# A change to a kernel

A Trainium2 kernel in raw Bass. Each change is traced through the code before it is run; then its result is given, and at the end why.

## The inputs

From the reference program:

~~~python
D_MODEL = 1024
BATCH = 1
SEQ = 256
DEPTH = 2
DEC_BATCH = 8
DEC_SEQ = 4
PAST_LEN = 256
PAGE_SIZE = 128
HEAD_DIM = 64
H_A = 8
H_B = 8
KV_B = 2
G_B = H_B // KV_B
H_IDX = 8
D_IDX = 64
MOBA_BLOCK = 256
MOBA_TOPK = 3
DSA_TOPK = 256
NUM_BUCKETS = 32
MAX_DISTANCE = 128
D_CONV = D_MODEL
CONV_W = 3
N_GROUPS = 4
EXPERTS_PER_GROUP = 8
N_EXPERTS = N_GROUPS * EXPERTS_PER_GROUP
EXPERT_TOPK = 2
D_EXPERT = D_MODEL // 2
EXPERT_ROWS = 128
MOBA_Q_CHUNK = 32
DSA_Q_CHUNK = 128
LN_EPS = 1e-5
N_ATTN_LAYERS = (DEPTH + 1) // 2
N_CONV_LAYERS = DEPTH // 2
ATTN_COLS = (H_A * HEAD_DIM, H_A * HEAD_DIM, H_A * HEAD_DIM,
             H_B * HEAD_DIM, KV_B * HEAD_DIM, KV_B * HEAD_DIM,
             H_IDX * D_IDX, D_IDX, H_IDX)
ATTN_SPLITS = tuple(int(s) for s in np.cumsum(ATTN_COLS)[:-1])
ATTN_IN = sum(ATTN_COLS)
ATTN_OUT = (H_A + H_B) * HEAD_DIM
kernel_name = 'hybrid_moba_dsa_shortconv_hmoe_step'
F32 = jnp.float32
~~~

The reference program's inputs, by name, type and shape:

~~~text
x_prompt: float32 [1, 256, 1024]
x_sample: float32 [8, 4, 1024]
cache_k_a: float32 [1, 20, 128, 8, 64]
cache_v_a: float32 [1, 20, 128, 8, 64]
cache_k_b: float32 [1, 20, 128, 2, 64]
cache_v_b: float32 [1, 20, 128, 2, 64]
cache_k_idx: float32 [1, 20, 128, 64]
state_conv: float32 [1, 8, 2, 1024]
page_table: int32 [8, 2]
rel_bias: float32 [32, 16]
w_attn_in: float32 [1, 1024, 2888]
w_attn_out: float32 [1, 1024, 1024]
w_conv_in: float32 [1, 1024, 3072]
conv_w: float32 [1, 3, 1024]
w_conv_out: float32 [1, 1024, 1024]
w_router_group: float32 [2, 1024, 4]
b_router_group: float32 [2, 4]
w_router_expert: float32 [2, 1024, 32]
b_router_expert: float32 [2, 32]
w_exp_gate: float32 [2, 32, 1024, 512]
w_exp_up: float32 [2, 32, 1024, 512]
w_exp_down: float32 [2, 32, 512, 1024]
ln_g: float32 [2, 2, 1024]
ln_b: float32 [2, 2, 1024]
~~~

## The kernel

This version passes the check below. Parts that the changes do not touch are left out, as marked.

~~~python
import math
from contextlib import ExitStack
import numpy as np
import concourse.bass as bass
from concourse import mybir
F32 = mybir.dt.float32
I32 = mybir.dt.int32
U32 = mybir.dt.uint32
ALU = mybir.AluOpType
ACT = mybir.ActivationFunctionType
AX = mybir.AxisListType
D = 1024
DC = D // 128
SEQ = 256
DEC_B, DEC_T = 8, 4
NS = DEC_B * DEC_T
NTOK = SEQ + NS
TILES = [(0, 128), (128, 128), (256, NS)]
STEPS = (0, 2, 1)
# ... lines 20 to 22 left out
PAST, PAGE = 256, 128
N_PAGES = PAST // PAGE
NK_S = PAST + DEC_T
HD, HA, HB, KVB, HI = 64, 8, 8, 2, 8
HEADS = HA + HB
TOPK_P = 64
TOPK_S = 65
ROUNDS_P = TOPK_P // 8
ROUNDS_S = -(-TOPK_S // 8)
PADS_S = ROUNDS_S * 8 - TOPK_S
IDX_SCALE = 1.0 / math.sqrt(64 * HI)
QK_SCALE = 1.0 / math.sqrt(HD)
# ... lines 35 to 43 left out
QA, KA, QB, KB, QI, KI, KBS = 0, 4, 8, 12, 13, 17, 18
PROJ = ([(0, 128 * c, 128, QI + c, None, None) for c in range(4)]
# ... lines 46 to 51 left out
P_KI, P_IDX, P_VA, P_KB, P_END = 5, 8, 18, 24, 27
P_MOBA = 19
PROJ_END = [sum(1 for p in PROJ if p[0] <= k) for k in range(len(W_BLOCKS))]
C_ID, C_TRI, C_ONE, C_IOTA, C_STAY = 0, 128, 256, 384, 512
# ... lines 56 to 86 left out
def build_in(nc, t, ctx):
# ... lines 88 to 104 left out
    SLOT = 3 * DC * FE
# ... lines 106 to 109 left out
    X = common(3, D)
    XT = common(DC, NTOK)
# ... lines 112 to 129 left out
    WOUT, V, KTOK = slot0(DC, D), slot0(3, 648), slot0(3, 704)
    att = region(S0 + SLOT, TOTAL)
    WIN = [att(DC, 512) for _ in range(3)]
    att_rest = region(S0 + 2 * SLOT, TOTAL)
    QKVT, BM = att_rest(19, NTOK), att_rest(17, 256)
    PB, COMB = att_rest(5, 256), att_rest(4, 256)
    YT = XT
    sample = region(S0 + SLOT, S0 + SLOT + 3 * 4096)
# ... lines 138 to 145 stand in the diff
    work = region(WORK, S0)
    PTB, SELM, ACC, RELU = work(2, 2, 128), work(2, 256), work(2, 256), work(4, 256)
    YA = RELU
    SBIAS, SMASK, PS4, SCS = work(2, NK_S), work(NK_S), work(4, NK_S), work(NK_S + PADS_S)
    AC = work(C_END - C_STAY)
    TAB, RB = work(TABLE_W), work(17)
    MX, SUM, RIN = work(32), work(32), work(32)
    SMX, SSUM, SRIN, MX8, WVT, WV, WM, PGT, PN = work(4), work(4), work(4), work(8), work(8), work(2), work(2, 32), work(16), work(4, 32)
    REP, PAT, HM, NEW, OH = (AC[:, a - C_STAY:b - C_STAY] for a, b in (
# ... lines 155 to 170 left out
    bank = [ctx.enter_context(nc.psum_tensor(f"bank{i}", [128, 512], F32)) for i in range(8)]
    SHIFTS = 16
# ... lines 173 to 178 left out
    ld_const, ld_x, ld_small, ld_rb, ld_ln, ld_pt, ld_wout = (sem("ld_" + n) for n in ("const", "x", "small", "rb", "ln", "pt", "wout"))
# ... lines 180 to 183 left out
    xT_psum, xT_evac, proj_psum, proj_evac = (sem(n) for n in ("xT_psum", "xT_evac", "proj_psum", "proj_evac"))
    ktok_psum, ktok_evac = sem("ktok_psum"), sem("ktok_evac")
    idx_psum, idx_relu, idx_acc, sel_ready, comb_ready = (sem(n) for n in ("idx_psum", "idx_relu", "idx_acc", "sel_ready", "comb_ready"))
    att_S, att_scored, att_exp, att_p, att_T, att_Tevac, att_O, att_Oevac = (
        sem("att_" + n) for n in ("S", "scored", "exp", "p", "T", "Tevac", "O", "Oevac"))
    ld_k = [sem(f"ld_k{k}") for k in range(3)]
    ld_v, ld_v_pool = sem("ld_v"), sem("ld_v_pool")
    kt_psum, kt_evac, k_new, q_zero, q_cut, smp_S, smp_Sevac, smp_relu = (
        sem(n) for n in ("kt_psum", "kt_evac", "k_new", "q_zero", "q_cut", "smp_S", "smp_Sevac", "smp_relu"))
    w_psum, w_mat, sc_psum, sc_mask, rep_psum = (sem(n) for n in ("w_psum", "w_mat", "sc_psum", "sc_mask", "rep_psum"))
    smp_scored, smp_exp, smp_p, smp_T, smp_Tevac, smp_O, smp_cut, smp_yT, smp_y = (
        sem("smp_" + n) for n in ("scored", "exp", "p", "T", "Tevac", "O", "cut", "yT", "y"))
# ... lines 196 to 210 left out
    more = [{n: sem(f"more{i}_{n}") for n in ("scat", "w", "tok", "gath", "T", "Tevac", "gu", "silu", "h", "hT", "hTe", "dn", "y", "st", "more")} for i in range(DEPTH)]
    def linker(eng, own):
        n = [0]
        def link(ins):
            n[0] += 1
            ins.then_inc(own, 1)
            eng.wait_ge(own, n[0])
        return link
    def wait(eng, s, value):
        if isinstance(value, int) and value <= 0:
            return
        eng.wait_ge(s, value)
# ... lines 223 to 228 left out
        before = sum(1 for e in range(layer * NE) if slot_of(0, e) == slot_of(layer, u))
        return 16 * (before + 2 * i + u // 3 + 1)
    def store_count(layer, e):
        return 32 * (layer * (NE // NYO) + e // NYO + 1)
    NOWHERE = 4096
    NPAIR = NE // 2
    def row_loads(layer, q):
        return 16 * (layer * (NPAIR // 2) + q // 2 + 1)
    def ygath_count(layer, j):
# ... lines 238 to 243 stand in the diff
    k_caches = [(t["cache_k_a"].rearrange(pages), 0, 512), (t["cache_k_b"].rearrange(pages), 512, 128),
                (t["cache_k_idx"].rearrange("l p t d -> (l p) t d"), 640, 64)]
    v_caches = [(t["cache_v_a"].rearrange(pages), 0, 512), (t["cache_v_b"].rearrange(pages), 512, 128)]
    n_phys = k_caches[0][0].shape[0]
    def load_batch(eng, b, caches, buf, done):
        for pg in range(N_PAGES):
            page = eng.value_load(PGT[0:1, b * N_PAGES + pg:b * N_PAGES + pg + 1].bitcast(I32), min_val=0, max_val=n_phys - 1)
            for cache, lo, n in caches:
                eng.dma_start(buf[:, pg, lo:lo + n], cache[page]).then_inc(done, 16)
# ... lines 253 to 257 left out
    def _(sp):
# ... lines 259 to 261 left out
        sp.dma_start(X[:, 0:2, :], t["x_prompt"][0].rearrange("(t p) d -> p t d", p=128)).then_inc(ld_x, 16)
        sp.dma_start(X[0:NS, 2, :], t["x_sample"].rearrange("b t d -> (b t) d")).then_inc(ld_x, 16)
        for k, (lo, n) in enumerate(W_BLOCKS):
            if k >= 3:
                sp.wait_ge(proj_psum, PROJ_END[k - 3])
            sp.dma_start(WIN[k % 3][:, :, 0:n], w_in[:, :, lo:lo + n]).then_inc(ld_win[k % 3], 16)
# ... lines 268 to 272 left out
        sp.wait_ge(proj_evac, len(PROJ))
        sp.dma_start(t["new_v_a_prompt"].rearrange(flat).rearrange(tiled, p=128), V[:, 0:2, 0:512]).then_inc(st_rows, 16)
        sp.dma_start(t["new_v_b_prompt"].rearrange(flat).rearrange(tiled, p=128), V[:, 0:2, 512:640]).then_inc(st_rows, 16)
        sp.dma_start(t["new_v_a_sample"].rearrange(flat), V[0:NS, 2, 0:512]).then_inc(st_rows, 16)
        sp.dma_start(t["new_v_b_sample"].rearrange(flat), V[0:NS, 2, 512:640]).then_inc(st_rows, 16)
        sp.wait_ge(ld_pt, 16)
        for b in range(2):
            load_batch(sp, b, k_caches, KRAW[b], ld_k[b])
            load_batch(sp, b, v_caches, VRAW[b], ld_v)
        sp.wait_ge(ktok_evac, 6)
        sp.dma_start(t["new_k_a_prompt"].rearrange(flat).rearrange(tiled, p=128), KTOK[:, 0:2, 0:512]).then_inc(st_rows, 16)
        sp.dma_start(t["new_k_b_prompt"].rearrange(flat).rearrange(tiled, p=128), KTOK[:, 0:2, 512:640]).then_inc(st_rows, 16)
        sp.dma_start(t["new_k_idx_prompt"].rearrange("l b t d -> (l b t) d").rearrange(tiled, p=128), KTOK[:, 0:2, 640:704]).then_inc(st_rows, 16)
        sp.dma_start(t["new_k_a_sample"].rearrange(flat), KTOK[0:NS, 2, 0:512]).then_inc(st_rows, 16)
        sp.dma_start(t["new_k_b_sample"].rearrange(flat), KTOK[0:NS, 2, 512:640]).then_inc(st_rows, 16)
        sp.dma_start(t["new_k_idx_sample"].rearrange("l b t d -> (l b t) d"), KTOK[0:NS, 2, 640:704]).then_inc(st_rows, 16)
# ... lines 289 to 295 stand in the diff
            load_batch(sp, b, v_caches, VRAW[b], ld_v)
        sp.wait_ge(st_rows, 160)
        def load_gate_up(layer, e):
            i, u = e // 6, e % 6
            k = slot_of(layer, u)
            if e >= 3:
# ... lines 302 to 344 left out
        def load_conv(half, parts=range(3)):
            for part in parts:
                lo = part * D + half * 512
                sp.dma_start(WC[3 * half + part], w_cv[:, :, lo:lo + 512]).then_inc(ld_wc[half], 16)
# ... lines 349 to 368 left out
        for j, i in enumerate(STEPS):
            lo, n = TILES[i]
            sp.wait_ge(ln_done, 9 + j + 1)
            out = t["y_prompt"][0, lo:lo + n] if n == 128 else t["y_sample"].rearrange("b t d -> (b t) d")
            sp.dma_start(out, X[0:n, i, :]).then_inc(st_out, 16)
        sp.wait_ge(st_out, 80)
    @block.gpsimd
    def _(pool):
        nc.gpsimd.memset(ZERO.bitcast(I32), NTOK).then_inc(zero_set, 1)
# ... lines 378 to 381 left out
        nc.gpsimd.tensor_scalar(TOKF, TOKI.bitcast(I32), float(-NOWHERE), None, ALU.add).then_inc(zero_set, 1)
# ... lines 383 to 393 left out
        pool.wait_ge(st_tab, 32)
        for a in range(128 // SHIFTS):
            rows = slice(SHIFTS * a, SHIFTS * (a + 1))
            pool.dma_start(BM[rows], skew(DIST0 - 128 - SHIFTS * a, [[pitch - 1, SHIFTS], [TABLE_W, 17], [1, 256]])).then_inc(ld_bias, 16)
        for q in range(4):
            for g in range(2):
# ... lines 400 to 407 stand in the diff
                pool.wait_ge(ld_bias, 16 * N_BIAS)
            pool.wait_ge(sel_ready, qt + 1)
# ... lines 410 to 426 stand in the diff
                pool.wait_ge(ln_stat, 3 * k + j + 1)
                nc.gpsimd.tensor_tensor(RSTD[0:n, i:i + 1], VE[0:n, i:i + 1], NEGH[0:n], ALU.pow).then_inc(ln_rstd, 1)
        def experts(layer):
            base = NE * layer
            s = more[layer]
            pool.wait_ge(ln_done, 6 * layer + 3)
# ... lines 433 to 435 left out
            for q in range(NPAIR):
                Q = NPAIR * layer + q
                pool.wait_ge(ix_ready, Q + 1)
                wait(pool, xg_T, Q - 1)
                pool.indirect_dma_start(
                    out=XROW[:, q % 2, :], out_offset=None, in_=xrows_d[layer],
                    in_offset=bass.IndirectOffsetOnAxis(ap=IDXG[:, q % 2:q % 2 + 1].bitcast(I32), axis=0),
                    bounds_check=NTOK - 1, oob_is_err=False).then_inc(xr_ld[q % 2], 16)
# ... lines 444 to 447 left out
            with pool.If(full > 0):
# ... lines 449 to 454 left out
                with pool.Fori(1, PASSES) as r:
                    with pool.Fori(0, NE) as e:
# ... lines 457 to 461 left out
                        pool.indirect_dma_start(
                            out=XG[0:CAP, :], out_offset=None, in_=xrows_d[layer],
                            in_offset=bass.IndirectOffsetOnAxis(ap=IDXC[0:CAP, 0:1].bitcast(I32), axis=0),
                            bounds_check=NTOK - 1, oob_is_err=False).then_inc(s["gath"], 16)
# ... lines 466 to 493 left out
    def _(act):
        def copy(out, in_):
            return nc.scalar.copy(out, in_)
# ... lines 497 to 500 left out
        act.dma_start(PGT[0:1, :].bitcast(I32), t["page_table"].rearrange("(o b) n -> o (b n)", o=1)).then_inc(ld_pt, 16)
        def evac_xT(k, steps=range(3)):
            for j in steps:
                lo, n = TILES[STEPS[j]]
# ... lines 505 to 508 left out
        def route(layer):
            for j, i in enumerate(STEPS):
                lo, rows = TILES[i]
                act.wait_ge(ln_done, 6 * layer + j + 1)
                act.dma_start(xrows_d[layer][lo:lo + rows], X[0:rows, i, :]).then_inc(st_x, 16)
# ... lines 514 to 521 left out
        copy(TAB[0:17, :], bank[7][0:17, 0:TABLE_W]).then_inc(tab_sb, 1)
        act.wait_ge(tab_sb, 1)
        for lo, n in ((0, 16), (16, 1)):
            act.dma_start(table_d[:, lo:lo + n, :].rearrange("p h n -> h p n"),
                          TAB[lo:lo + n, :].unsqueeze(1).to_broadcast([n, SHIFTS, TABLE_W])).then_inc(st_tab, 16)
        evac_xT(0)
        def evac_proj(g):
            _, _, n, chunk, tile, col = PROJ[g]
            act.wait_ge(proj_psum, g + 1)
            src = bank[proj_bank(g)]
            if (tile, n) == (2, 512):
                for r in range(4):
                    last = copy(V[0:NS, 2, n // 4 * r:n // 4 * (r + 1)], src[NS * r:NS * r + NS, 0:n // 4])
                last.then_inc(proj_evac, 1)
            elif chunk is None:
                rows = TILES[tile][1]
                copy(V[0:rows, tile, col:col + n], src[0:rows, 0:n]).then_inc(proj_evac, 1)
            elif chunk == KB:
                copy(QKVT[:, KB, :], src[:, 0:NTOK])
                copy(QKVT[0:64, KBS, :], src[64:128, 0:NTOK])
                copy(QKVT[64:128, KBS, :], src[0:64, 0:NTOK]).then_inc(proj_evac, 1)
            elif chunk == KI:
                copy(QKVT[0:64, KI, :], src[0:64, 0:NTOK])
                copy(QKVT[64:128, KI, :], src[0:64, 0:NTOK]).then_inc(proj_evac, 1)
            else:
                copy(QKVT[:, chunk, :], src[:, 0:NTOK]).then_inc(proj_evac, 1)
        def relu_idx(i):
            n = 128 * (i // HI + 1)
            act.wait_ge(idx_psum, i + 1)
            wait(act, idx_acc, i - 3)
            nc.scalar.activation(RELU[:, i % 4, 0:n], bank[i % 4][:, 0:n], ACT.Relu).then_inc(idx_relu, 1)
        def exps(u):
            n = 128 * (u % 2 + 1)
            act.wait_ge(att_scored, u + 1)
            nc.scalar.activation(PB[:, u % NP, 0:n], PB[:, u % NP, 0:n], ACT.Exp, bias=MX[:, u:u + 1], scale=-1.0,
                                 accum_out=SUM[:, u:u + 1]).then_inc(att_exp, 1)
# ... lines 558 to 572 stand in the diff
                relu_idx(2 * (g - P_IDX))
                relu_idx(2 * (g - P_IDX) + 1)
        act.wait_ge(idx_acc, 2 * HI)
        for u in range(AHEAD):
            exps(u)
        for k in range(P_END - P_MOBA):
# ... lines 579 to 600 stand in the diff
                nc.scalar.activation(PS4[:, j, :], PS4[:, j, :], ACT.Exp, bias=SMX[:, j:j + 1],
                                     accum_out=SSUM[:, j:j + 1]).then_inc(smp_exp, 1)
            for j in js:
                act.wait_ge(smp_T, j + 1)
                copy(PT[:, j, :, :], bank[2 + j % 2][:, 0:384].rearrange("p (a b) -> p a b", b=128)).then_inc(smp_Tevac, 1)
        for mixer in range(2):
            act.wait_ge(smp_yT, mixer + 1)
            copy(YT[:, 4 * mixer:4 * mixer + 4, SEQ:NTOK],
                 bank[4 + mixer][:, 0:4 * NS].rearrange("p (c n) -> p c n", c=4)).then_inc(smp_y, 1)
        def experts(layer):
            base = NE * layer
            def store(row0, table, y, done):
                for h in range(2):
                    act.dma_start(table[bass.ds(row0, CAP), 512 * h:512 * h + 512], y[CAP * h:CAP * h + CAP]).then_inc(done, 16)
            def gathered(i, v):
# ... lines 616 to 618 left out
                wait(act, gu_psum, 2 * Q - 2)
                for half in range(2):
                    last = copy(XGT[v][:, 4 * half:4 * half + 4, :],
                                bank[half][:, 0:8 * CAP].rearrange("p (c n) -> p c n", c=4))
                last.then_inc(xg_evac, 1)
            def output(i, u):
# ... lines 625 to 627 left out
                wait(act, st_y[b], store_count(layer, e) - 32)
                copy(YO[0:2 * CAP, b, :], bank[6 + k][0:2 * CAP, :]).then_inc(y_evac, 1)
                act.wait_ge(y_evac, E + 1)
                store(e * CAP, yslot_d[layer], YO[0:2 * CAP, b, :], st_y[b])
            def step(i, u, before, nxt):
                E, k = base + number(i, u), u % 2
                act.wait_ge(gu_psum, E + 1)
                wait(act, ht_T, E - 1)
# ... lines 636 to 642 left out
            for i, (_, n) in enumerate(TILES):
                nc.scalar.activation(X[0:n, i, :], X[0:n, i, :], ACT.Copy, scale=ALPHA).then_inc(x_alpha, 1)
# ... lines 645 to 652 left out
            with act.If(full > 0):
                with act.Fori(1, PASSES) as r:
                    with act.Fori(0, NE) as e:
                        n = (r - 1) * NE + e
                        act.wait_ge(s["T"], n + 1)
                        copy(XGT[0][:, :, 0:CAP], bank[0][:, 0:DC * CAP].rearrange("p (c n) -> p c n", c=DC)).then_inc(s["Tevac"], 1)
# ... lines 659 to 662 left out
                        copy(YO[0:2 * CAP, 0, :], bank[6][0:2 * CAP, :]).then_inc(s["y"], 1)
# ... lines 664 to 673 left out
        copy(SCT, bank[7][:, 0:DC * 19].rearrange("p (c n) -> p c n", c=DC)).then_inc(cv_in, 1)
        evac_xT(2)
        for j in range(DC):
            k = j % 2
            act.wait_ge(cv_psum, 3 * j + 1)
            wait(act, cv_u, j - 1)
            copy(HSB[:, k, :], bank[3 * k][:, 0:NTOK]).then_inc(cv_h, 1)
        act.wait_ge(cv_lT, 1)
        copy(ULT[0:18, 0:512], bank[6][0:18, :])
        copy(ULT[0:18, 512:D], bank[7][0:18, :]).then_inc(cv_lsb, 1)
# ... lines 684 to 686 left out
    def _(dve):
        link = linker(dve, dve_own)
        V_ = nc.vector
        V_.memset(RB[0:33, :], 0.0).then_inc(rb_set, 1)
        dve.wait_ge(rb_set, 1)
        V_.memset(RB[32:33, :], NEG).then_inc(rb_zero, 1)
        def evac_ktok(g):
            dve.wait_ge(ktok_psum, g + 1)
# ... lines 695 to 701 stand in the diff
            acc, w = ACC[:, qt, 0:n], V[:, qt, 640 + h:641 + h]
            dve.wait_ge(idx_relu, i + 1)
            if h == 0:
                V_.tensor_scalar(acc, RELU[:, i % 4, 0:n], w, None, ALU.mult).then_inc(idx_acc, 1)
            else:
                V_.scalar_tensor_tensor(acc, RELU[:, i % 4, 0:n], w, acc, ALU.mult, ALU.add).then_inc(idx_acc, 1)
            dve.wait_ge(idx_acc, i + 1)
        dve.wait_ge(ld_bias, 16 * N_BIAS)
        def select_top(scores, rounds, rows):
            for _ in range(rounds):
                link(V_.max(MX8[0:rows, :], scores))
                link(V_.match_replace(scores, MX8[0:rows, :], scores, TAKEN))
        def select_prompt(r):
            qt = r // ROUNDS_P
            n = 128 * (qt + 1)
            acc = ACC[:, qt, 0:n]
            if r % ROUNDS_P == 0:
                link(V_.scalar_tensor_tensor(acc, acc, IDX_SCALE, BM[:, 16, 128:256] if qt == 0 else BM[:, 16, :], ALU.mult, ALU.add))
            select_top(acc, 1, 128)
            if r % ROUNDS_P == ROUNDS_P - 1:
                V_.tensor_scalar(SELM[:, qt, 0:n], acc, TAKEN / 2, NEG, ALU.is_ge, ALU.mult).then_inc(sel_ready, 1)
        def score(u):
            h, qt = u // 2, u % 2
            n = 128 * (qt + 1)
            dve.wait_ge(att_S, u + 1)
            wait(dve, att_T, u - NP + 1)
            if h < HA:
                bias = BM[:, h, 128:256] if qt == 0 else BM[:, h, :]
            else:
                dve.wait_ge(comb_ready, u - 2 * HA + 1)
                bias = COMB[:, u % 4, 0:n]
            V_.tensor_tensor_reduce(PB[:, u % NP, 0:n], bank[S_BANKS[u % NSB]][:, 0:n], bias, -QK_SCALE, 3e38,
                                    ALU.add, ALU.min, MX[:, u:u + 1]).then_inc(att_scored, 1)
        def norm(u):
            n = 128 * (u % 2 + 1)
# ... lines 737 to 775 stand in the diff
            link(V_.reciprocal(SRIN[:, j:j + 1], SSUM[:, j:j + 1]))
            link(V_.tensor_scalar(PS4[:, j, :], PS4[:, j, :], SRIN[:, j:j + 1], None, ALU.mult))
            V_.tensor_tensor(PN[:, j, :].rearrange("p (b q) -> p b q", b=DEC_B),
                             PS4[:, j, PAST:NK_S].unsqueeze(1).to_broadcast([128, DEC_B, DEC_T]),
                             NEW[:, 32 * g:32 * g + 32].rearrange("p (b q) -> p b q", b=DEC_B), ALU.mult).then_inc(smp_p, 1)
        norm_sample(0)
        norm_sample(1)
        dve.wait_ge(sc_psum, 1)
        V_.memset(SCS[0:NS, NK_S:NK_S + PADS_S], -TAKEN)
        link(V_.scalar_tensor_tensor(SCS[0:NS, 0:NK_S], bank[7][0:NS, 0:NK_S], IDX_SCALE, SMASK[0:NS, :], ALU.mult, ALU.add))
        select_top(SCS[0:NS, :], ROUNDS_S, NS)
        V_.tensor_scalar(SMASK[0:NS, :], SCS[0:NS, 0:NK_S], TAKEN / 2, NEG, ALU.is_ge, ALU.mult).then_inc(sc_mask, 1)
        mask = HM.unsqueeze(2).to_broadcast([128, 8, HD])
        for g in range(2):
            dve.wait_ge(smp_O, g + 1)
            V_.tensor_tensor(OM[:, 0, g, :].rearrange("p (h d) -> p h d", h=HA),
                             bank[4 + g][:, :].rearrange("p (h d) -> p h d", h=HA), mask, ALU.mult).then_inc(smp_cut, 1)
        dve.wait_ge(smp_Sevac, 2)
        for g in range(2):
            dve.wait_ge(rep_psum, g + 1)
            link(V_.tensor_tensor_reduce(PS4[:, 2 + g, :], bank[6 + g][:, 0:NK_S], PS4[:, 2 + g, :], QK_SCALE, -3e38,
                                         ALU.add, ALU.max, SMX[:, 2 + g:3 + g]))
            V_.tensor_scalar(SMX[:, 2 + g:3 + g], SMX[:, 2 + g:3 + g], -1.0, None, ALU.mult).then_inc(smp_scored, 1)
# ... lines 799 to 808 left out
        def norm_rows(k, j):
# ... lines 810 to 815 left out
            V_.tensor_scalar(VE[0:n, i:i + 1], MV[0:n, i, 1:2], EPS, None, ALU.add).then_inc(ln_stat, 1)
# ... lines 817 to 819 left out
            V_.scalar_tensor_tensor(x, x, RSTD[0:n, i:i + 1], LNP[0:n, 1, :], ALU.mult, ALU.add).then_inc(ln_done, 1)
# ... lines 821 to 832 left out
        def choose(layer, j):
# ... lines 834 to 842 left out
            V_.tensor_scalar(GT[0:n, 0:1], TOP8[0:n, 0:1], -1.0, None, ALU.mult).then_inc(ro_top, 1)
# ... lines 844 to 851 left out
            V_.tensor_scalar(GT[0:n, 1:2], TOP8[0:n, 0:1], -1.0, None, ALU.mult).then_inc(ro_top, 1)
# ... lines 853 to 855 left out
            V_.tensor_tensor(HOT[0:n, i, :], HOTK[0:n, 2 * i, :], HOTK[0:n, 2 * i + 1, :], ALU.add).then_inc(ro_hot, 1)
# ... lines 857 to 863 left out
        def choose_rows(layer, i, v):
            q = 3 * i + v
            Q = NE // 2 * layer + q
            if not (isinstance(q, int) and q == 0):
                dve.wait_ge(oh_ready, Q)
                V_.tensor_scalar(SLOTQ, SLOTQ, float(-2 * CAP), None, ALU.add).then_inc(oh_slot, 1)
            dve.wait_ge(oh_slot, Q + 1)
            v = q % 2
            wait(dve, ix_psum, Q - 1)
# ... lines 873 to 880 left out
        def find_rows(layer, q):
            Q = NPAIR * layer + q
            dve.wait_ge(ix_psum, Q + 1)
            wait(dve, xr_ld[q % 2], row_loads(layer, q) - 16)
            V_.tensor_scalar(IDXG[:, q % 2:q % 2 + 1].bitcast(I32), bank[q % 2][:, 0:1], float(NOWHERE), None,
                             ALU.add).then_inc(ix_ready, 1)
# ... lines 887 to 924 left out
        def experts(layer):
            base = NE * layer
            def hidden(i, u, q):
# ... lines 928 to 930 left out
                V_.tensor_tensor(h, h, bank[2 + k][CAP:2 * CAP, :], ALU.mult).then_inc(h_done, 1)
# ... lines 932 to 934 left out
                wait(dve, dn_psum, E - 1)
# ... lines 936 to 943 left out
            with dve.If(full > 0):
                with dve.Fori(1, PASSES) as r:
                    with dve.Fori(0, NE) as e:
                        n = (r - 1) * NE + e
                        dve.wait_ge(s["silu"], n + 1)
                        V_.tensor_tensor(HID[CAP:2 * CAP, 0, :], HID[CAP:2 * CAP, 0, :], bank[2][CAP:2 * CAP, :], ALU.mult).then_inc(s["h"], 1)
# ... lines 950 to 954 left out
            for j, i in enumerate(STEPS):
# ... lines 956 to 958 left out
                for k in range(2):
                    dve.wait_ge(ygath[2 * j % 4 + k], ygath_count(layer, 2 * j + k))
                    V_.scalar_tensor_tensor(x, YG[0:n, 2 * j % 4 + k, :], GATE[0:n, 2 * i + k:2 * i + k + 1], x,
                                            ALU.mult, ALU.add).then_inc(y_used, 1)
# ... lines 963 to 969 left out
        for j in range(DC):
# ... lines 971 to 978 left out
            V_.tensor_tensor(us[:, :, 2:6], HSB[:, k, SEQ:NTOK].rearrange("p (b q) -> p b q", b=DEC_B),
                             gate_c[:, SEQ:NTOK].rearrange("p (b q) -> p b q", b=DEC_B), ALU.mult).then_inc(cv_u, 1)
# ... lines 981 to 989 left out
            V_.tensor_tensor(ZT[:, j, :], CB[:, k, :], bank[3 * k + 1][:, 0:NTOK], ALU.mult).then_inc(cv_z, 1)
# ... lines 991 to 993 left out
    def _(pe):
        mm = nc.tensor.matmul
        def tr(out, in_, n):
            return nc.tensor.transpose(out, in_, ID[0:n, 0:n] if n is not None else ID[CAP:2 * CAP, CAP:2 * CAP])
        pe.wait_ge(ld_const, 32)
        pe.wait_ge(ld_rb, 16)
        mm(bank[7][0:17, 0:TABLE_W], RB[0:33, :], OH[0:33, :], start=True, stop=True).then_inc(tab_psum, 1)
        def transpose_x(k, steps=range(3)):
            for j in steps:
                i = STEPS[j]
                n = TILES[i][1]
                for half in range(2):
                    m = 6 * k + 2 * j + half
                    wait(pe, xT_evac, m - 1)
# ... lines 1008 to 1014 left out
        def project_in(g):
            load, lo, n, chunk, tile, _ = PROJ[g]
            if g == 0 or PROJ[g - 1][0] != load:
                pe.wait_ge(ld_win[load % 3], 16 * (load // 3 + 1))
            wait(pe, proj_evac, g - 3 if g < P_MOBA else g - 1)
            w = WIN[load % 3][:, :, lo:lo + n]
            out = bank[proj_bank(g)]
            for c in range(DC):
                if (tile, n) == (2, 512):
                    for r in range(4):
                        last = mm(out[NS * r:NS * r + NS, 0:n // 4], XT[:, c, SEQ:NTOK], w[:, c, n // 4 * r:n // 4 * (r + 1)],
                                  start=c == 0, stop=c == DC - 1)
                elif chunk is None:
                    tok, rows = TILES[tile]
                    last = mm(out[0:rows, 0:n], XT[:, c, tok:tok + rows], w[:, c, :], start=c == 0, stop=c == DC - 1)
                else:
                    last = mm(out[0:n, 0:NTOK], w[:, c, :], XT[:, c, :], start=c == 0, stop=c == DC - 1)
# ... lines 1032 to 1039 stand in the diff
            else:
                tr(out[0:n, 0:128], QKVT[:, KB, lo:lo + n], 128)
                last = tr(out[0:n, 128:192], QKVT[0:64, KI, lo:lo + n], 64)
            last.then_inc(ktok_psum, 1)
        def index_scores(i):
            qt, h = i // HI, i % HI
            p, n = 64 * (h % 2), 128 * (qt + 1)
            wait(pe, idx_relu, i - 3)
            mm(bank[i % 4][:, 0:n], QKVT[p:p + 64, QI + h // 2, 128 * qt:128 * qt + 128], QKVT[p:p + 64, KI, 0:n],
               start=True, stop=True).then_inc(idx_psum, 1)
        def scores(u):
            h, qt = u // 2, u % 2
            n, p = 128 * (qt + 1), 64 * (h % 2)
            if h < HA:
                q, k = QA + h // 2, KA + h // 2
            else:
                b = h - HA
                q, k = QB + b // 2, KB if b % 2 == b // (HB // KVB) else KBS
            wait(pe, att_scored, u - NSB + 1)
            mm(bank[S_BANKS[u % NSB]][:, 0:n], QKVT[p:p + 64, q, 128 * qt:128 * qt + 128], QKVT[p:p + 64, k, 0:n],
# ... lines 1060 to 1076 stand in the diff
        def unit(u):
            if u + AHEAD == 2 * HA:
                pe.wait_ge(proj_evac, P_KB)
            if u + AHEAD < 2 * HEADS:
                scores(u + AHEAD)
            transpose_p(u)
            if u >= 1:
                if u - 1 == 2 * HA:
                    pe.wait_ge(proj_evac, P_END)
                values(u - 1)
        for g in range(P_MOBA):
            project_in(g)
            if g == P_IDX:
                pe.wait_ge(proj_evac, P_KI)
            if P_IDX <= g < P_IDX + HI:
# ... lines 1092 to 1097 stand in the diff
        for k in range(P_END - P_MOBA):
# ... lines 1099 to 1112 stand in the diff
                for r in range(4):
                    last = mm(bank[4][NS * r:NS * r + NS, 0:D // 4], feat[:, c, lo:lo + NS],
                              w[:, c, D // 4 * r:D // 4 * (r + 1)], start=c == 0, stop=c == DC - 1)
            last.then_inc(op_psum, 1)
        def project(i, half, feat, w, chunks=range(DC)):
            lo, n = TILES[i]
            for c in chunks:
                rows = YA[:, c, lo:lo + n] if feat is YT and c < 4 and lo < SEQ else feat[:, c, lo:lo + n]
                last = mm(bank[2 * i + half][0:n, :], rows, w[:, c, 512 * half:512 * half + 512],
# ... lines 1122 to 1159 stand in the diff
            last = mm(bank[7][0:NS, 0:NK_S], WM[:, g, :], RIS[g], start=g == 0, stop=g == 1)
        last.then_inc(sc_psum, 1)
        def transpose_sample(j):
            pe.wait_ge(smp_p, j + 1)
            for kt in range(2):
                tr(bank[2 + j % 2][:, 128 * kt:128 * kt + 128], PS4[:, j, 128 * kt:128 * kt + 128], 128)
            tr(bank[2 + j % 2][0:NS, 256:384], PN[:, j, :], 128).then_inc(smp_T, 1)
        def values_sample(mixer, g, lo, n):
            for kt in range(3):
                for r in range(4):
                    rows = slice(32 * r, 32 * r + 32)
                    v = VRAW[4 * g + r][:, kt, lo:lo + n] if kt < 2 else V[0:NS, 2, lo:lo + n]
                    p = PT[:, 2 * mixer + g, kt, rows] if kt < 2 else PT[0:NS, 2 * mixer + g, 2, rows]
                    last = mm(bank[4 + 2 * mixer + g][rows, 0:n], p, v, start=kt == 0, stop=kt == 2)
            last.then_inc(smp_O, 1)
        def to_tokens(mixer):
            pe.wait_ge(smp_cut, 2 * mixer + 2)
            for c in range(4):
                for g in range(2):
# ... lines 1179 to 1184 stand in the diff
        for g in range(2):
            pe.wait_ge(ld_v, 16 * 2 * N_PAGES * 2 * (g + 1))
            pe.wait_ge(ld_v_pool, 16 * 2 * N_PAGES * 4)
            values_sample(0, g, 0, 512)
            if g == 0:
                pe.wait_ge(ld_wout, 16)
                project(0, 0, YT, WOUT)
        pe.wait_ge(sc_mask, 1)
        for g in range(2):
            mm(bank[6 + g][:, 0:NK_S], REP[0:NS, 128 * g:128 * g + 128], SMASK[0:NS, :], start=True, stop=True).then_inc(rep_psum, 1)
        to_tokens(0)
        project(0, 1, YT, WOUT, range(0, 4))
        for j in range(2, 4):
            transpose_sample(j)
        pe.wait_ge(smp_Tevac, 4)
        for g in range(2):
            values_sample(1, g, 512, 128)
        project(0, 1, YT, WOUT, range(4, DC))
# ... lines 1203 to 1211 left out
        def ranks(layer, j):
            pe.wait_ge(ro_hot, 3 * layer + j + 1)
            out, (_, n) = bank[RK_BANKS[j]], TILES[STEPS[j]]
            for q in range(j):
                rows = TILES[STEPS[q]][1]
                mm(out[0:n, 0:NE], ONE[0:rows, 0:n], HOT[0:rows, STEPS[q], :], start=q == 0, stop=False)
            last = mm(out[0:n, 0:NE], TRI[0:n, 0:n], HOT[0:n, STEPS[j], :], start=j == 0, stop=True)
            if j == 2:
                for q in range(3):
                    rows = TILES[STEPS[q]][1]
# ... lines 1222 to 1239 left out
        def experts(layer):
            base = NE * layer
            def chunk(x, c):
# ... lines 1243 to 1266 left out
            def gathered(q):
                Q = NPAIR * layer + q
                pe.wait_ge(xr_ld[q % 2], row_loads(layer, q))
                wait(pe, xg_evac, Q)
# ... lines 1271 to 1274 left out
            def output(i, u):
                E, k, s = base + number(i, u), u % 2, slot_of(layer, u)
                pe.wait_ge(ht_evac, E + 1)
                wait(pe, y_evac, E - 1)
                pe.wait_ge(ld_wd[s], slot_loads(layer, i, u))
                down(HT[:, k, :, :], WD[s], bank[6 + k]).then_inc(dn_psum, 1)
            def step(i, u, before):
# ... lines 1282 to 1284 left out
                wait(pe, h_done, E - 1)
# ... lines 1286 to 1387 left out
~~~

## The check

Each version is built for the chip and then run in the instruction-level simulator with its race detector on. The run must end, and the outputs must be finite and agree with the reference within bounds. A version can fail by a data race, a semaphore race, a deadlock, NaN or inf, wrong values, a read of memory that it has not written, or a refusal by the build. The simulator fills memory that was never written with NaN and refuses most reads of bytes that still belong to an earlier tile.

## Change 1, to the kernel above

~~~diff
--- before.py
+++ after.py
@@ -138,8 +138,8 @@
     KRAW = [sample(N_PAGES, 704) for _ in range(2)]
     KTB = [sample(6, NK_S) for _ in range(2)]
     over_bm = region(S0 + 2 * SLOT + 19 * NTOK, TOTAL)
-    VRAW = [sample(N_PAGES, 640) for _ in range(2)] + [over_bm(N_PAGES, 640) for _ in range(4)] + [a[:, :, 0:640] for a in KRAW]
     KRAW.append(over_bm(N_PAGES, 704))
+    VRAW = [sample(N_PAGES, 640) for _ in range(2)] + [over_bm(N_PAGES, 640) for _ in range(4)] + [a[:, :, 0:640] for a in KRAW[0:2]]
     OM = region(S0 + SLOT + 2 * N_PAGES * 704, S0 + 2 * SLOT)(2, 2, 512)
     QAS, QBS, QIS, PT = sample(4, DEC_B, 32), sample(DEC_B, 32), sample(DEC_B, 32), sample(4, 3, 128)
     RIS = [sample(NK_S) for _ in range(2)]
@@ -238,6 +238,11 @@
         return 16 * (layer * (2 if j % 4 < 2 else 1) + j // 4 + 1)
     AHEAD, NP, NSB = 2, 5, 2
     S_BANKS = (0, 1)
+    def t_bank(u):
+        return 2 + u % 2 if u < 2 * HA else 2
+    def o_bank(u):
+        return 4 + (u // 4) % 2 if u < 2 * HA else 3
+    KEY_BANK = 7
     def proj_bank(g):
         return 4 + g % 4 if g < P_MOBA else 6 + g % 2
     pages = "l p t h d -> (l p) t (h d)"
@@ -289,7 +294,7 @@
         for b in range(2, DEC_B):
             wait(sp, kt_psum, 3 * (b - 2))
             if b == 2:
-                sp.wait_ge(att_Oevac, HEADS // 2)
+                sp.wait_ge(att_scored, 2 * HA)
             load_batch(sp, b, k_caches, KRAW[b % 3], ld_k[b % 3])
         for b in range(6, DEC_B):
             sp.wait_ge(kt_psum, 3 * (b + 1))
@@ -400,8 +405,7 @@
                 pool.dma_start(SBIAS[32 * q:32 * q + 32, g, :],
                                skew(DIST0 - PAST + 8 * g * TABLE_W, [[TABLE_W, 8], [pitch - 1, 4], [1, NK_S]])).then_inc(ld_bias, 16)
         pool.dma_start(SMASK[0:NS, :], skew(DIST0 - PAST + 16 * TABLE_W, [[0, 8], [pitch - 1, 4], [1, NK_S]])).then_inc(ld_bias, 16)
-        pool.wait_ge(proj_evac, len(PROJ))
-        for u in range(2 * HB):
+        def combine_mask(u):
             h, qt = HA + u // 2, u % 2
             n = 128 * (qt + 1)
             if u == 0:
@@ -410,17 +414,24 @@
             wait(pool, att_scored, 2 * HA + u - 3)
             nc.gpsimd.tensor_tensor(COMB[:, u % 4, 0:n], BM[:, h, 256 - n:256] if qt == 0 else BM[:, h, 0:n],
                                     SELM[:, qt, 0:n], ALU.add).then_inc(comb_ready, 1)
-        for b in range(DEC_B):
+        def new_keys(b):
             lo = SEQ + DEC_T * b
             wait(pool, smp_S, b - 1)
             nc.gpsimd.tensor_copy(KTB[b % 2][:, 0:4, PAST:NK_S], QKVT[:, KA:KA + 4, lo:lo + DEC_T])
             nc.gpsimd.tensor_copy(KTB[b % 2][:, 4, PAST:NK_S], QKVT[:, KB, lo:lo + DEC_T])
             nc.gpsimd.tensor_copy(KTB[b % 2][0:64, 5, PAST:NK_S], QKVT[0:64, KI, lo:lo + DEC_T]).then_inc(k_new, 1)
-            if b == 1:
-                pool.wait_ge(ld_pt, 16)
-                pool.wait_ge(att_Oevac, HEADS // 2)
-                for v in range(2, 6):
-                    load_batch(pool, v, v_caches, VRAW[v], ld_v_pool)
+        for u in range(4):
+            combine_mask(u)
+        pool.wait_ge(proj_evac, P_END)
+        for b in range(DEC_B):
+            new_keys(b)
+            for u in (4 + 2 * b, 5 + 2 * b):
+                if u < 2 * HB:
+                    combine_mask(u)
+        pool.wait_ge(ld_pt, 16)
+        pool.wait_ge(att_Oevac, HEADS // 2)
+        for v in range(2, 6):
+            load_batch(pool, v, v_caches, VRAW[v], ld_v_pool)
         def rstd(k):
             for j, i in enumerate(STEPS):
                 n = TILES[i][1]
@@ -558,15 +569,17 @@
         def evac_T(u):
             act.wait_ge(att_T, u + 1)
             wait(act, att_O, u - 1)
-            copy(PTB[:, u % 2, 0:u % 2 + 1, :], bank[2 + u % 2][:, 0:128 * (u % 2 + 1)].rearrange("p (a b) -> p a b", b=128)).then_inc(att_Tevac, 1)
+            copy(PTB[:, u % 2, 0:u % 2 + 1, :], bank[t_bank(u)][:, 0:128 * (u % 2 + 1)].rearrange("p (a b) -> p a b", b=128)).then_inc(att_Tevac, 1)
+        def evac_O(c):
+            act.wait_ge(att_O, 4 * c + 4)
+            y = YA[:, c, :] if c < HA // 2 else YT[:, c, 0:SEQ]
+            copy(y, bank[o_bank(4 * c)][:, 0:SEQ]).then_inc(att_Oevac, 1)
         def unit(u):
             evac_T(u)
             if u + AHEAD < 2 * HEADS:
                 exps(u + AHEAD)
-            if u % 4 == 3:
-                act.wait_ge(att_O, u + 1)
-                y = YA[:, u // 4, :] if u < 2 * HA else YT[:, u // 4, 0:SEQ]
-                copy(y, bank[4 + (u // 4) % 2][:, 0:SEQ]).then_inc(att_Oevac, 1)
+            if u % 4 == 0 and u > 0:
+                evac_O(u // 4 - 1)
         for g in range(P_MOBA):
             evac_proj(g)
             if P_IDX <= g < P_IDX + HI:
@@ -579,22 +592,28 @@
             evac_proj(P_MOBA + k)
             unit(2 * k)
             unit(2 * k + 1)
-        for u in range(2 * HA, 2 * HEADS):
-            unit(u)
+        def evac_keys(b, j):
+            wait(act, smp_S, b - 1)
+            act.wait_ge(kt_psum, 3 * b + j + 1)
+            src = bank[KEY_BANK][:, :].rearrange("p (a b) -> p a b", b=128)
+            if j < 2:
+                copy(KTB[b % 2][:, 0:4, 128 * j:128 * j + 128], src).then_inc(kt_evac, 1)
+            else:
+                copy(KTB[b % 2][:, 4, 0:PAST], src[:, 0:2, :])
+                copy(KTB[b % 2][0:64, 5, 0:PAST], src[0:64, 2:4, :]).then_inc(kt_evac, 1)
+        def relu_sample(g):
+            act.wait_ge(smp_S, 4 * g + 4)
+            nc.scalar.activation(RIS[g], bank[6][:, 0:NK_S], ACT.Relu).then_inc(smp_relu, 1)
         for b in range(DEC_B):
-            wait(act, smp_S, b - 1)
-            for j in range(3):
-                g = 3 * b + j
-                act.wait_ge(kt_psum, g + 1)
-                src = bank[g % 4][:, :].rearrange("p (a b) -> p a b", b=128)
-                if j < 2:
-                    copy(KTB[b % 2][:, 0:4, 128 * j:128 * j + 128], src).then_inc(kt_evac, 1)
-                else:
-                    copy(KTB[b % 2][:, 4, 0:PAST], src[:, 0:2, :])
-                    copy(KTB[b % 2][0:64, 5, 0:PAST], src[0:64, 2:4, :]).then_inc(kt_evac, 1)
-            if b % 4 == 3:
-                act.wait_ge(smp_S, b + 1)
-                nc.scalar.activation(RIS[b // 4], bank[6][:, 0:NK_S], ACT.Relu).then_inc(smp_relu, 1)
+            unit(2 * HA + 2 * b)
+            evac_keys(b, 0)
+            unit(2 * HA + 2 * b + 1)
+            evac_keys(b, 1)
+            if b == 4:
+                relu_sample(0)
+            evac_keys(b, 2)
+        evac_O(HEADS // 2 - 1)
+        relu_sample(1)
         for js in ((0, 1), (2, 3)):
             for j in js:
                 act.wait_ge(smp_scored, j + 1)
@@ -695,7 +714,7 @@
             i, part = g // 2, g % 2
             n = TILES[i][1]
             lo, cols = (0, 512) if part == 0 else (512, 192)
-            V_.tensor_copy(KTOK[0:n, i, lo:lo + cols], bank[6 + g % 2][0:n, 0:cols]).then_inc(ktok_evac, 1)
+            V_.tensor_copy(KTOK[0:n, i, lo:lo + cols], bank[4 + g % 3][0:n, 0:cols]).then_inc(ktok_evac, 1)
         for i in range(2 * HI):
             qt, h = i // HI, i % HI
             n = 128 * (qt + 1)
@@ -737,39 +756,49 @@
             dve.wait_ge(att_exp, u + 1)
             link(V_.reciprocal(RIN[:, u:u + 1], SUM[:, u:u + 1]))
             V_.tensor_scalar(PB[:, u % NP, 0:n], PB[:, u % NP, 0:n], RIN[:, u:u + 1], None, ALU.mult).then_inc(att_p, 1)
+        def weigh_heads():
+            dve.wait_ge(w_psum, 1)
+            for g in range(2):
+                link(V_.tensor_tensor(WVT, bank[3][:, 8 * g:8 * g + 8], HM, ALU.mult))
+                link(V_.tensor_reduce(WV[:, g:g + 1], WVT, AX.X, ALU.add))
+                V_.tensor_scalar(WM[:, g, :], PAT[:, 32 * g:32 * g + 32], WV[:, g:g + 1], None, ALU.mult).then_inc(w_mat, 1)
+        def cut_queries():
+            dve.wait_ge(proj_evac, P_END)
+            V_.memset(QAS, 0.0)
+            V_.memset(QBS, 0.0).then_inc(q_zero, 1)
+            dve.wait_ge(q_zero, 1)
+            for h in range(HA):
+                p, c = 64 * (h % 2), h // 2
+                kv = 64 * (h // (HB // KVB))
+                def cut(lo, chunk):
+                    return QKVT[lo:lo + 64, chunk, SEQ:NTOK].rearrange("p (b q) -> p b q", b=DEC_B)
+                V_.tensor_copy(QAS[p:p + 64, c, :, 4 * h:4 * h + 4], cut(p, QA + c))
+                V_.tensor_copy(QBS[kv:kv + 64, :, 4 * h:4 * h + 4], cut(p, QB + c))
+                last = V_.tensor_copy(QIS[0:64, :, 4 * h:4 * h + 4], cut(p, QI + c))
+            last.then_inc(q_cut, 1)
+        def bias_sample(g):
+            dve.wait_ge(smp_S, 4 * g + 4)
+            link(V_.tensor_tensor_reduce(PS4[:, g, :], bank[4][:, 0:NK_S], SBIAS[:, 0, :], QK_SCALE, -3e38,
+                                         ALU.add, ALU.max, SMX[:, g:g + 1]))
+            V_.tensor_scalar(SMX[:, g:g + 1], SMX[:, g:g + 1], -1.0, None, ALU.mult).then_inc(smp_scored, 1)
+            V_.tensor_tensor(PS4[:, 2 + g, :], bank[5][:, 0:NK_S], SBIAS[:, 1, :], ALU.add).then_inc(smp_Sevac, 1)
         for r in range(2 * ROUNDS_P):
             select_prompt(r)
+        weigh_heads()
         for u in range(AHEAD):
             score(u)
         for u in range(2 * HEADS):
             norm(u)
             if u + AHEAD < 2 * HEADS:
                 score(u + AHEAD)
-            if u % 2 == 1 and u > 2 * HA and (u - 2 * HA) // 2 < 6:
-                evac_ktok((u - 2 * HA) // 2)
-        V_.memset(QAS, 0.0)
-        V_.memset(QBS, 0.0).then_inc(q_zero, 1)
-        dve.wait_ge(q_zero, 1)
-        for h in range(HA):
-            p, c = 64 * (h % 2), h // 2
-            kv = 64 * (h // (HB // KVB))
-            def cut(lo, chunk):
-                return QKVT[lo:lo + 64, chunk, SEQ:NTOK].rearrange("p (b q) -> p b q", b=DEC_B)
-            V_.tensor_copy(QAS[p:p + 64, c, :, 4 * h:4 * h + 4], cut(p, QA + c))
-            V_.tensor_copy(QBS[kv:kv + 64, :, 4 * h:4 * h + 4], cut(p, QB + c))
-            last = V_.tensor_copy(QIS[0:64, :, 4 * h:4 * h + 4], cut(p, QI + c))
-        last.then_inc(q_cut, 1)
-        dve.wait_ge(w_psum, 1)
-        for g in range(2):
-            link(V_.tensor_tensor(WVT, bank[7][:, 8 * g:8 * g + 8], HM, ALU.mult))
-            link(V_.tensor_reduce(WV[:, g:g + 1], WVT, AX.X, ALU.add))
-            V_.tensor_scalar(WM[:, g, :], PAT[:, 32 * g:32 * g + 32], WV[:, g:g + 1], None, ALU.mult).then_inc(w_mat, 1)
-        for g in range(2):
-            dve.wait_ge(smp_S, 4 * g + 4)
-            link(V_.tensor_tensor_reduce(PS4[:, g, :], bank[4][:, 0:NK_S], SBIAS[:, 0, :], QK_SCALE, -3e38,
-                                         ALU.add, ALU.max, SMX[:, g:g + 1]))
-            V_.tensor_scalar(SMX[:, g:g + 1], SMX[:, g:g + 1], -1.0, None, ALU.mult).then_inc(smp_scored, 1)
-            V_.tensor_tensor(PS4[:, 2 + g, :], bank[5][:, 0:NK_S], SBIAS[:, 1, :], ALU.add).then_inc(smp_Sevac, 1)
+            if u == 2 * HA - 1:
+                cut_queries()
+            if 2 * HA <= u < 2 * HA + 2:
+                for g in range(3):
+                    evac_ktok(3 * (u - 2 * HA) + g)
+            if u == 2 * HA + 9:
+                bias_sample(0)
+        bias_sample(1)
         def norm_sample(j):
             g = j % 2
             dve.wait_ge(smp_exp, j + 1)
@@ -1032,8 +1061,8 @@
             last.then_inc(proj_psum, 1)
         def keys_to_tokens(g):
             (lo, n), part = TILES[g // 2], g % 2
-            wait(pe, ktok_evac, g - 1)
-            out = bank[6 + g % 2]
+            wait(pe, ktok_evac, g - 2)
+            out = bank[4 + g % 3]
             if part == 0:
                 for c in range(4):
                     last = tr(out[0:n, 128 * c:128 * c + 128], QKVT[:, KA + c, lo:lo + n], 128)
@@ -1060,17 +1089,17 @@
                start=True, stop=True).then_inc(att_S, 1)
         def transpose_p(u):
             pe.wait_ge(att_p, u + 1)
-            wait(pe, att_Tevac, u - 1)
+            wait(pe, att_Tevac, u - 1 if u < 2 * HA else u)
             for kt in range(u % 2 + 1):
-                last = tr(bank[2 + u % 2][:, 128 * kt:128 * kt + 128], PB[:, u % NP, 128 * kt:128 * kt + 128], 128)
+                last = tr(bank[t_bank(u)][:, 128 * kt:128 * kt + 128], PB[:, u % NP, 128 * kt:128 * kt + 128], 128)
             last.then_inc(att_T, 1)
         def values(u):
             h, qt = u // 2, u % 2
             pe.wait_ge(att_Tevac, u + 1)
             if u % 4 == 0:
-                wait(pe, att_Oevac, u // 4 - 1)
+                wait(pe, att_Oevac, u // 4 - 1 if u <= 2 * HA else u // 4)
             col = 64 * h if h < HA else 512 + 64 * ((h - HA) // (HB // KVB))
-            out = bank[4 + (h // 2) % 2][64 * (h % 2):64 * (h % 2) + 64, 128 * qt:128 * qt + 128]
+            out = bank[o_bank(u)][64 * (h % 2):64 * (h % 2) + 64, 128 * qt:128 * qt + 128]
             for kt in range(qt + 1):
                 last = mm(out, V[:, kt, col:col + 64], PTB[:, u % 2, kt, :], start=kt == 0, stop=kt == qt)
             last.then_inc(att_O, 1)
@@ -1092,6 +1121,9 @@
                 index_scores(2 * (g - P_IDX))
                 index_scores(2 * (g - P_IDX) + 1)
         pe.wait_ge(idx_relu, 2 * HI)
+        for g in range(2):
+            last = mm(bank[3][:, 8 * g:8 * g + 8], REP[0:NS, 128 * g:128 * g + 128], V[0:NS, 2, 640:648], start=True, stop=True)
+        last.then_inc(w_psum, 1)
         pe.wait_ge(proj_evac, P_VA - 2)
         for u in range(AHEAD):
             scores(u)
@@ -1099,14 +1131,53 @@
             project_in(P_MOBA + k)
             if k == 0:
                 pe.wait_ge(proj_evac, P_VA)
+                pe.wait_ge(w_mat, 2)
             unit(2 * k)
             unit(2 * k + 1)
+        def transpose_keys(b, j):
+            pe.wait_ge(ld_k[b % 3], 16 * 3 * N_PAGES * (b // 3 + 1))
+            wait(pe, kt_evac, 3 * b + j)
+            out = bank[KEY_BANK]
+            if j < 2:
+                for c in range(4):
+                    last = tr(out[:, 128 * c:128 * c + 128], KRAW[b % 3][:, j, 128 * c:128 * c + 128], 128)
+            else:
+                for pg in range(N_PAGES):
+                    tr(out[:, 128 * pg:128 * pg + 128], KRAW[b % 3][:, pg, 512:640], 128)
+                    last = tr(out[0:64, 256 + 128 * pg:384 + 128 * pg], KRAW[b % 3][:, pg, 640:704], 128)
+            last.then_inc(kt_psum, 1)
+        def scores_sample(b):
+            pe.wait_ge(kt_evac, 3 * b + 3)
+            pe.wait_ge(k_new, b + 1)
+            if b == 0:
+                pe.wait_ge(q_cut, 1)
+                pe.wait_ge(ktok_evac, 6)
+            if b == 4:
+                pe.wait_ge(smp_Sevac, 1)
+                pe.wait_ge(smp_relu, 1)
+            rows = slice(32 * (b % 4), 32 * (b % 4) + 32)
+            for c in range(4):
+                mm(bank[4][rows, 0:NK_S], QAS[:, c, b, :], KTB[b % 2][:, c, :], start=c == 0, stop=c == 3)
+            mm(bank[5][rows, 0:NK_S], QBS[:, b, :], KTB[b % 2][:, 4, :], start=True, stop=True)
+            mm(bank[6][rows, 0:NK_S], QIS[0:64, b, :], KTB[b % 2][0:64, 5, :], start=True, stop=True).then_inc(smp_S, 1)
         pe.wait_ge(proj_evac, P_END)
-        for u in range(2 * HA, 2 * HEADS):
-            unit(u)
-            if u % 2 == 1 and (u - 2 * HA) // 2 < 6:
-                keys_to_tokens((u - 2 * HA) // 2)
+        for b in range(DEC_B):
+            unit(2 * HA + 2 * b)
+            if b == 0:
+                pe.wait_ge(att_Oevac, HA // 2)
+                for g in range(3):
+                    keys_to_tokens(g)
+            transpose_keys(b, 0)
+            unit(2 * HA + 2 * b + 1)
+            if b == 0:
+                for g in range(3, 6):
+                    keys_to_tokens(g)
+            transpose_keys(b, 1)
+            if b > 0:
+                scores_sample(b - 1)
+            transpose_keys(b, 2)
         values(2 * HEADS - 1)
+        scores_sample(DEC_B - 1)
         def project_small(feat, w):
             lo = TILES[2][0]
             for c in range(DC):
@@ -1122,38 +1193,7 @@
                           start=c == 0, stop=c == DC - 1)
             if half == 1 and chunks[-1] == DC - 1:
                 last.then_inc(op_psum, 1)
-        pe.wait_ge(att_Oevac, HEADS // 2)
-        for g in range(2):
-            last = mm(bank[7][:, 8 * g:8 * g + 8], REP[0:NS, 128 * g:128 * g + 128], V[0:NS, 2, 640:648], start=True, stop=True)
-        last.then_inc(w_psum, 1)
-        pe.wait_ge(q_cut, 1)
-        def transpose_keys(b):
-            pe.wait_ge(ld_k[b % 3], 16 * 3 * N_PAGES * (b // 3 + 1))
-            for j in range(3):
-                g = 3 * b + j
-                wait(pe, kt_evac, g - 3)
-                if j < 2:
-                    for c in range(4):
-                        last = tr(bank[g % 4][:, 128 * c:128 * c + 128], KRAW[b % 3][:, j, 128 * c:128 * c + 128], 128)
-                else:
-                    for pg in range(N_PAGES):
-                        tr(bank[g % 4][:, 128 * pg:128 * pg + 128], KRAW[b % 3][:, pg, 512:640], 128)
-                        last = tr(bank[g % 4][0:64, 256 + 128 * pg:384 + 128 * pg], KRAW[b % 3][:, pg, 640:704], 128)
-                last.then_inc(kt_psum, 1)
-        transpose_keys(0)
-        for b in range(DEC_B):
-            if b + 1 < DEC_B:
-                transpose_keys(b + 1)
-            pe.wait_ge(kt_evac, 3 * b + 3)
-            pe.wait_ge(k_new, b + 1)
-            if b == 4:
-                pe.wait_ge(smp_Sevac, 1)
-                pe.wait_ge(smp_relu, 1)
-            rows = slice(32 * (b % 4), 32 * (b % 4) + 32)
-            for c in range(4):
-                mm(bank[4][rows, 0:NK_S], QAS[:, c, b, :], KTB[b % 2][:, c, :], start=c == 0, stop=c == 3)
-            mm(bank[5][rows, 0:NK_S], QBS[:, b, :], KTB[b % 2][:, 4, :], start=True, stop=True)
-            mm(bank[6][rows, 0:NK_S], QIS[0:64, b, :], KTB[b % 2][0:64, 5, :], start=True, stop=True).then_inc(smp_S, 1)
+        pe.wait_ge(kt_evac, 3 * DEC_B)
         pe.wait_ge(smp_relu, 2)
         pe.wait_ge(w_mat, 2)
         for g in range(2):
@@ -1179,6 +1219,7 @@
                     last = mm(bank[4 + mixer][:, NS * c:NS * c + NS], OM[:, mixer, g, 128 * c:128 * c + 128],
                               PAT[:, 32 * g:32 * g + 32], start=g == 0, stop=g == 1)
             last.then_inc(smp_yT, 1)
+        pe.wait_ge(att_Oevac, HEADS // 2)
         for j in range(2):
             transpose_sample(j)
         pe.wait_ge(smp_Tevac, 2)
~~~

### Trace

1. The hunks in order.
 - Regions: `KRAW[2]` moves to the front of `over_bm`; `VRAW[2..5]` follow it; aliases come from `KRAW[0:2]`.
 - New `t_bank`, `o_bank`, `KEY_BANK = 7`.
 - SP: batch 2 waits `att_scored` 16 instead of `att_Oevac` 8.
 - Pool: `combine_mask` and `new_keys` interleaved; V loads moved to the end.
 - ACT: `evac_O` moved one unit later; key evacuation and sample relu interleaved with DSA units.
 - DVE: `evac_ktok` reads banks 4 to 6; `weigh_heads` (bank 3), `cut_queries` and `bias_sample(0)` move earlier.
 - PE: `keys_to_tokens` on banks 4 to 6; new waits in `transpose_p` and `values`; the weight matmul goes to bank 3; key transposes and sample scores are interleaved; `att_Oevac` 8 is waited for before `transpose_sample`.

2. Regions, in fp32 words. `over_bm` begins after QKVT, where BM begins. BM is 17*256 = 4352, PB 1280, COMB 1024, ending at 6656. `KRAW[2]` takes 0..1407, which is BM heads 0 to 5 (the last in part). `VRAW[2..5]` take 1408..6527. The total is unchanged. `KRAW` has three entries when VRAW is built, but `[0:2]` keeps VRAW at eight.

3. Is BM still read when `KRAW[2]` lands? Heads 0 to 7 are read directly by `score(u)` for u < 16, each ending in `.then_inc(att_scored, 1)`. `sp.wait_ge(att_scored, 2 * HA)` covers them. `combine_mask` reads heads 8 to 15, from word 2048, and `select_prompt` reads row 16, from 4096. Neither overlaps 0..1407. `VRAW[2..5]` do cover heads 8 to 15, PB and COMB, but Pool issues them after its own last mask and after `att_Oevac` 8, which follows all 32 units. Closed.

4. KRAW rotation. Batch 3 into `KRAW[0]` waits `kt_psum` 3, batch 7 into `KRAW[1]` waits 15; each count covers the previous user. `VRAW[6]` waits 21 and `VRAW[7]` 24, after batches 6 and 7 are transposed. `ld_k[b % 3]` expects 96 per batch (six DMAs of 16), and a refill is issued only after the previous batch was consumed, so no increments mix.

5. The `sample` region lies over WIN. KTB, QAS, QBS, QIS and RIS are now written earlier. `new_keys` and `cut_queries` both follow `proj_evac` `P_END`, and PE passes that same wait before the key transposes that ACT evacuates, so no projection still reads WIN. COMB is at `S0 + 2 * SLOT` and beyond; WIN is 3*4096 = 12288 = SLOT words, so masks 0 to 3 before `P_END` touch no WIN word.

6. Bank 3 for the index weights. The last index matmul there is released by `pe.wait_ge(idx_relu, 2 * HI)`. The operand `V[0:NS, 2, 640:648]` belongs to projections 5 to 7 by the constants (`P_KI` 5, `P_IDX` 8); `project_in(18)` already waited `proj_evac` 15. The constants REP, PAT and HM share AC with OH, which PE reads after `ld_const`; DVE reads after `w_psum`, later still. Two `start=True` matmuls in one bank clear bits only, as the Trainium skill's PSUM page says, and neither accumulates. Unit 1 is the first to write bank 3 again, after `pe.wait_ge(w_mat, 2)`. DVE runs `weigh_heads` before `score(0)`, while PE issues `scores(0)`, `scores(1)` and `project_in(19)`, none of which needs an unscored unit. No cycle.

7. Transpose bank. For u >= 16 only bank 2 is used; `transpose_p(u)` waits `att_Tevac` u, the evacuation of u-1. At u = 16 that also frees banks 2 and 3 of units 14 and 15. ACT's `evac_T(u-1)` needs `att_O` u-2, issued earlier on PE.

8. Output bank. `values(16)` goes to bank 3 after `att_Tevac` 17, so unit 15's transposes are out. `values(20)` waits `att_Oevac` 5. That is `evac_O(4)` in ACT `unit(20)`, needing `att_O` 20, given by `values(19)` in PE `unit(20)`; `values(20)` is in PE `unit(21)`. Units 24 and 28 wait 6 and 7 likewise. For u < 16, `values(8)` waits 1 and `values(12)` 2, enough for alternating banks 4 and 5. `evac_O(3)` reads bank 5 in ACT `unit(16)`.

9. Banks 4, 5, 6 for token keys. After `unit(16)` PE waits `att_Oevac` 4, so 4 and 5 are free; projection 26 in bank 6 was covered by `P_END`. Steps 0 to 2 need no evacuation; 3 to 5 wait `ktok_evac` 1 to 3. DVE evacuates three at u = 16, three at u = 17; PE issues the first three before `unit(17)`, whose `norm(17)` comes later on DVE. `scores_sample(0)` waits `ktok_evac` 6 before overwriting these banks.

10. Bank 7. Its last projection is 25, covered by `P_END`. Each `transpose_keys(b, j)` waits `kt_evac` 3b+j, the previous evacuation. The later `sc_psum` matmul waits 24.

11. Does the interleave deadlock? First trip: PE `unit(16)`, tokens, keys (0,0), `unit(17)`, tokens, (0,1), (0,2). ACT follows the same order; `exps(18)` needs `score(18)`, which needs mask 2, made before Pool's `P_END` wait. `P_END` comes from ACT's `evac_proj(26)` ahead of ACT units 14 and 15, so DVE's `cut_queries` at u = 15 is met.

 General trip: `new_keys(b)` waits `smp_S` b-1, from `scores_sample(b-2)` in PE trip b-1, after unit 15+2b. Masks 4+2b and 5+2b behind it feed `score(20+2b)` and later, which that PE trip does not need. `scores_sample(b)` in trip b+1 needs `k_new` b+1; Pool's preceding mask 3+2b needs only `att_scored` 16+2b. No cycle.

12. Trip 4 is tight. PE: `unit(24)`, (4,0), `unit(25)`, (4,1), `scores_sample(3)`, (4,2). ACT: up to `evac_keys(4,1)`, then `relu_sample(0)` on `smp_S` 4, then (4,2). PE reaches `scores_sample(3)` on `kt_evac` 12 without needing (4,1) evacuated. DVE does `norm(25)` and `score(27)` before `bias_sample(0)`, so ACT's `exps(27)` is served. `scores_sample(4)`, in trip 5, waits `smp_Sevac` 1 and `smp_relu` 1, so banks 4 to 6 are read out first.

13. KTB halves. Pool and ACT writes for b both wait `smp_S` b-1, the readers of b-2. They write disjoint columns (256..259 against 0..255), and the score waits both `kt_evac` 3b+3 and `k_new` b+1.

14. The tail. `values(31)` precedes `scores_sample(7)`. ACT finishes (7,2), `evac_O(7)`, then `relu_sample(1)` on `smp_S` 8. DVE `bias_sample(1)` precedes `norm_sample(0)`. `transpose_sample` writes banks 2 and 3 after `att_Oevac` 8; bank 2 was freed by `att_Tevac` 32, waited in `values(31)`. `values_sample(0, g)` overwrites banks 4 and 5 after `smp_p` 2, later on DVE's strict FIFO than both reads. YT chunk 4 is written at unit 20, after all XT projections; the prompt projection comes after `att_Oevac` 8.

15. No new operand breaks an engine rule: Pool touches only SBUF, each matmul stays within 512 columns, and each output starts on a quadrant. The left-out lines show no moved name. The riskiest new access is the early load of `KRAW[2]` over BM, closed by `sp.wait_ge(att_scored, 2 * HA)` together with the new placement; the riskiest order is trip 4, closed in step 12. The forecast is a pass, with residual risk in unprinted lines.

Verdict before the run: it passes the check (chance of passing: 85 in 100).

### Result

The version read memory that it had not written, or went out of bounds.

~~~text
RuntimeError: Attempt to read data for psum tensor bank2 (id: 3) accessed memory that's partially uninitialized
~~~

## Trying a fix

The message reports a PSUM read of `bank2` over elements partly never written; it names no instruction. `transpose_sample(0)` writes columns 0 to 255 on all 128 partitions, but columns 256 to 383 only on `[0:NS, 256:384]`, 32 partitions. ACT then copies `bank[2 + j % 2][:, 0:384]` into `PT` on all 128. Before the change, full-width key transposes into `bank[g % 4]` had filled banks 2 and 3. `out = bank[KEY_BANK]` sends them all to bank 7, and the printed earlier writes to bank 2 stop at column 255; the left-out ones likely do not fill the rest. A repair must limit the copy to written elements. `values_sample` reads only `PT[0:NS, ...]` for the third block, so splitting the copy suffices. It also mends `bank3` and the second pair; a dummy fill would add pointless work.

~~~diff
--- before.py
+++ after.py
@@ -622,5 +622,6 @@
             for j in js:
                 act.wait_ge(smp_T, j + 1)
-                copy(PT[:, j, :, :], bank[2 + j % 2][:, 0:384].rearrange("p (a b) -> p a b", b=128)).then_inc(smp_Tevac, 1)
+                copy(PT[:, j, 0:2, :], bank[2 + j % 2][:, 0:256].rearrange("p (a b) -> p a b", b=128))
+                copy(PT[0:NS, j, 2, :], bank[2 + j % 2][0:NS, 256:384]).then_inc(smp_Tevac, 1)
         for mixer in range(2):
             act.wait_ge(smp_yT, mixer + 1)
~~~

Both copies read exactly what `transpose_sample` writes, and both feed exactly what `values_sample` reads. The increment stays on the later ACT copy, so `smp_Tevac` still counts once per j, as other paired copies in the kernel do. No region or bank moves. The remaining risk is another fault hidden behind the stop: a left-out reader relying on old contents of banks 0 to 3, or a race in the reordered tail. That risk is modest. Chance of passing: 85 in 100.

The patched version passed the check.

The run confirms that splitting the copy clears this check and that nothing hidden behind it fails there; the patched version was not run on a chip. The patch cures the fault: the unwritten words are no longer read. It gives up none of the interleaving and adds one ACT copy per j. The loop's single body mends banks 2 and 3 alike, though bank 3 was not tested alone. The two runs bear out for bank 2 that no left-out write fills the whole gap, since dropping that part of the read was the only difference; for bank 3 it remains a guess. The try's "must" is too strong: a write to the missing words before the copy would also meet the check.

## Why change 1 failed

The deciding rule is the stated check: a copy out of PSUM may cover only memory that was written. Full-width key transposes had met it for these lines by filling the words in passing. On a chip the words would be old PSUM contents, since the Trainium skill's PSUM page has data persist within a process. No printed reader uses them, so only the checker objects there (not run on a chip).

The trace in hindsight. Step 14 stopped short. It rightly says "`transpose_sample` writes banks 2 and 3 after `att_Oevac` 8" but settles only when those banks may be overwritten. No step asked whether the full-height read after `smp_T` is covered by the transposes that signal it. Step 10 followed the key transposes to bank 7 without asking what their full-width writes had left in banks 0 to 3.

The printed diff shows the move: the removed `bank[g % 4][:, 128 * c:128 * c + 128]` and the new `out = bank[KEY_BANK]`. The unchanged copy and `[0:NS, 256:384]` are printed too.

Step 3 also understates the overlap. `VRAW[2..5]`, words 1408 to 6527, cover the end of head 5, heads 6 and 7, and row 16 as well. Its conclusion holds, since the `att_Oevac` 8 wait follows all those readers. Step 15 forecast a pass, which the run refuted, and named the `KRAW[2]` load as the riskiest access, which was not the fault.

To carry over. When a change moves writes away from a PSUM bank or a stretch of SBUF, compare the partitions and columns of every remaining read there with what the remaining writers fill; a wider read may have depended on the moved writes to initialise words, even words whose values nothing uses.
